# A change to a kernel

A Trainium2 kernel in raw Bass. Each change is traced through the code before it is run; then its result is given, and at the end why.

## The inputs

From the reference program:

~~~python
D_MODEL = 1024
BATCH = 1
SEQ = 256
DEPTH = 2
CHUNK = 64
Q_BLOCK = 128
N_A_LAYERS = DEPTH // 2
N_B_LAYERS = DEPTH - N_A_LAYERS
CONV_WIDTH = 31
N_HEADS = 8
QK_NOPE_DIM = 128
QK_ROPE_DIM = 64
QK_DIM = QK_NOPE_DIM + QK_ROPE_DIM
V_HEAD_DIM = 128
KV_LORA_RANK = D_MODEL // 4
Q_LORA_RANK = 3 * KV_LORA_RANK // 2
ROPE_THETA = 10000.0
SOFTMAX_SCALE = QK_DIM ** -0.5
N_GROUPS = 4
EXPERTS_PER_GROUP = 8
N_EXPERTS = N_GROUPS * EXPERTS_PER_GROUP
TOP_K_IN_GROUP = 2
D_EXPERT = D_MODEL // 2
EPS = 1e-6
MASK_VALUE = -1e30
kernel_name = "conv_mla_yoco_hier_moe_block"
_drawn_inputs = setup_inputs
def setup_inputs(seed: int = 0) -> dict:
    key = jax.random.key(seed)
    ks = iter(jax.random.split(key, 40))
    def nrm(shape, scale):
        return jax.random.normal(next(ks), shape, jnp.float32) * scale
    def gain(shape):
        return 1.0 + nrm(shape, 0.05)
    D, NA, NB, L = D_MODEL, N_A_LAYERS, N_B_LAYERS, DEPTH
    x = nrm((BATCH, SEQ, D), 1.0)
    offsets = jax.random.randint(next(ks), (BATCH, 1), 0, 64) * CHUNK
    positions = (jnp.arange(SEQ, dtype=jnp.int32)[None, :] + offsets).astype(jnp.int32)
    return {
        "x": x,
        "positions": positions,
        "a_norm_g": gain((NA, D)),
        "a_pw1_w": nrm((NA, D, 2 * D), D ** -0.5),
        "a_pw1_b": nrm((NA, 2 * D), 0.01),
        "a_dw_w": nrm((NA, CONV_WIDTH, D), CONV_WIDTH ** -0.5),
        "a_dw_b": nrm((NA, D), 0.01),
        "a_ln_g": gain((NA, D)),
        "a_ln_b": nrm((NA, D), 0.01),
        "a_pw2_w": nrm((NA, D, D), D ** -0.5),
        "a_pw2_b": nrm((NA, D), 0.01),
        "kv_norm_g": gain((D,)),
        "w_dkv": nrm((D, KV_LORA_RANK), D ** -0.5),
        "kv_latent_g": gain((KV_LORA_RANK,)),
        "w_kr": nrm((D, QK_ROPE_DIM), D ** -0.5),
        "w_ukv": nrm((KV_LORA_RANK, N_HEADS * (QK_NOPE_DIM + V_HEAD_DIM)), KV_LORA_RANK ** -0.5),
        "k_norm_g": gain((QK_DIM,)),
        "b_norm_g": gain((NB, D)),
        "w_dq": nrm((NB, D, Q_LORA_RANK), D ** -0.5),
        "q_latent_g": gain((NB, Q_LORA_RANK)),
        "w_uq": nrm((NB, Q_LORA_RANK, N_HEADS * QK_DIM), Q_LORA_RANK ** -0.5),
        "q_norm_g": gain((NB, QK_DIM)),
        "w_o": nrm((NB, N_HEADS * V_HEAD_DIM, D), (N_HEADS * V_HEAD_DIM) ** -0.5),
        "ffn_norm_g": gain((L, D)),
        "w_group": nrm((L, D, N_GROUPS), D ** -0.5),
        "b_group": nrm((L, N_GROUPS), 0.01),
        "w_router": nrm((L, D, N_EXPERTS), D ** -0.5),
        "b_router": nrm((L, N_EXPERTS), 0.01),
        "w_gate_up": nrm((L, N_EXPERTS, D, 2 * D_EXPERT), D ** -0.5),
        "w_down": nrm((L, N_EXPERTS, D_EXPERT, D), D_EXPERT ** -0.5),
    }
def setup_inputs(seed=0):
    import zlib
    import numpy as np
    out = dict(_drawn_inputs(seed))
    spreads = {}
    factors = {'a_pw1_b': 4.057,
     'a_ln_b': 4.956,
     'a_pw2_b': 2.751,
     'kv_latent_g': 2.836,
     'k_norm_g': 4.324,
     'b_norm_g': 3.982,
     'q_latent_g': 3.818,
     'q_norm_g': 3.104,
     'b_group': 3.074,
     'b_router': 3.521}
    for name, (base, spread) in spreads.items():
        noise = np.random.default_rng([zlib.crc32(name.encode()), seed]).standard_normal(out[name].shape)
        drawn = base * np.exp(spread * noise) if base else spread * noise
        out[name] = jnp.asarray(drawn.astype(out[name].dtype))
    for name, factor in factors.items():
        out[name] = (out[name] * factor).astype(out[name].dtype)
    return out
~~~

## The kernel

This version passes the check below. Parts that the changes do not touch are left out, as marked.

~~~python
from contextlib import ExitStack
import numpy as np
import concourse.bass as bass
from concourse import mybir
ALU = mybir.AluOpType
ACT = mybir.ActivationFunctionType
F32 = mybir.dt.float32
F32R = mybir.dt.float32r
I32 = mybir.dt.int32
AX_X = mybir.AxisListType.X
P = 128
EPS = 1e-6
NEG = 1e30
CAP = 64
# ... lines 15 to 17 left out
GROUPS = 4
SPLIT = 4
def trunk_kernel(nc: bass.Bass, a, out):
    _, S, D = a["x"].shape
    L, NE, _, FF2 = a["w_gate_up"].shape
    F = FF2 // 2
    TT = S // P
    KD = D // P
    KF = F // P
    CW = a["a_dw_w"].shape[1]
# ... lines 28 to 32 left out
    QK = a["k_norm_g"].shape[0]
# ... lines 34 to 37 left out
    NR = GROUPS + NE
    PASSES = -(-S // CAP)
    PAIRS = NE // 2
    HALF = 512
    assert TT == 2 and D == 2 * HALF and NOPE == P and DV == P and PAIR == P and KF * P == F and NE == 32
    with ExitStack() as ctx:
        def sb(name, shape, dt=F32):
            return ctx.enter_context(nc.sbuf_tensor(name, shape, dt))
        def sem(name):
            return ctx.enter_context(nc.semaphore(name))
        bank = [ctx.enter_context(nc.psum_tensor(f"bank{i}", [P, HALF], F32)) for i in range(8)]
        UNIT = 4 * D
# ... lines 50 to 56 stand in the diff
        o3 = o2 + (RQ // P) * H * QK
        w_dkvr_sb = ring[:, 0:o1].rearrange("p (k c) -> p k c", k=KD)
        w_dq_sb = ring[:, o1:o2].rearrange("p (k c) -> p k c", k=KD)
        w_uq_sb = ring[:, o2:o3].rearrange("p (k c) -> p k c", k=RQ // P)
        w_ukv_sb = ring[:, 3 * UNIT:4 * UNIT].rearrange("p (k c) -> p k c", k=RKV // P)
        w_o_sb = ring[:, 4 * UNIT:6 * UNIT].rearrange("p (k c) -> p k c", k=H)
        assert o3 <= 3 * UNIT
        h = sb("h", [P, TT, D])
        xn = sb("xn", [P, TT, D])
        xT = sb("xT", [P, KD, S])
        NC_ = PASSES * NE + 2
        ident = sb("ident", [P, P])
        upto = sb("upto", [P, P])
        ones = sb("ones", [P, P])
# ... lines 71 to 76 stand in the diff
        iota_i = sb("iota_i", [P, CAP], I32)
        iota = sb("iota", [P, CAP])
        iota_m = sb("iota_m", [P, CAP])
        wr = sb("wr", [P, L, KD, NR])
        br = sb("br", [P, L, NR])
        qk_gr = sb("qk_gr", [P, 2, ROPE])
        mask = sb("mask", [P, S])
# ... lines 84 to 92 left out
        rr = sb("rr", [P, 4])
        lg = sb("lg", [P, TT, NR])
        gmx = sb("gmx", [P, TT])
        gex = sb("gex", [P, TT, GROUPS])
# ... lines 97 to 102 left out
        oh1 = sb("oh1", [P, TT, NE])
        oh2 = sb("oh2", [P, TT, NE])
        mx1 = sb("mx1", [P, TT])
        mx2 = sb("mx2", [P, TT])
        eix = sb("eix", [P, TT])
        w1 = sb("w1", [P, TT])
        w2 = sb("w2", [P, TT])
        picked = sb("picked", [P, TT, NE])
        slot = sb("slot", [P, TT, NC_])
        gate = sb("gate", [P, TT, NC_])
        cmx = sb("cmx", [P, 4])
        npairs_i = sb("npairs_i", [P, 1], I32)
# ... lines 115 to 120 left out
        with ExitStack() as dense:
            def dense_sb(name, shape, dt=F32):
                return dense.enter_context(nc.sbuf_tensor(name, shape, dt))
            xT2 = dense_sb("xT2", [P, KD, S])
            arena = dense_sb("arena", [P, 16640])
        with ExitStack() as sparse:
            def moe_sb(name, shape, dt=F32):
                return sparse.enter_context(nc.sbuf_tensor(name, shape, dt))
            x_hi, x_lo = moe_sb("x_hi", [P, TT, D], F32R), moe_sb("x_lo", [P, TT, D], F32R)
            w_hi, w_lo = moe_sb("w_hi", [P, SPLIT, D], F32R), moe_sb("w_lo", [P, SPLIT, D], F32R)
            xs = moe_sb("xs", [P, 2, KD, PAIR], F32R)
            hs = moe_sb("hs", [P, 2, KF, PAIR], F32R)
            pick = moe_sb("pick", [P, TT, PAIR], F32R)
            hid = moe_sb("hid", [P, 2, KF, CAP])
# ... lines 135 to 141 stand in the diff
        def view(offset, *shape):
            n = int(np.prod(shape))
            v = arena[:, offset:offset + n]
            if len(shape) == 1:
                return v
# ... lines 147 to 155 stand in the diff
        pw2_b_row = view(7168, D)
        q_tok = view(0, TT, H * QK)
        q_h = q_tok.rearrange("p t (h c) -> p t h c", h=H)
        k_tok = view(3072, TT, H, NOPE)
        krh = view(5120, TT, H, ROPE)
        qrr = view(6144, TT, H, ROPE)
        v_tok = view(7168, TT, H, DV)
        kTn = view(9216, H, S)
# ... lines 164 to 183 left out
        row_loads = []
# ... lines 185 to 195 left out
        def col(name, k=0, n=1):
            return cols[:, spots[name] + k:spots[name] + k + n]
        def over(ap, n):
            return ap.unsqueeze(2).to_broadcast([P, ap.shape[1], n])
        def sc_junk(i, n):
            return arena[:, 9216 + i * HALF:9216 + i * HALF + n]
        def head_block(n):
# ... lines 203 to 205 left out
            return (dst[0:ROPE if rot else P, 4 * hg:4 * hg + 4, t * P:(t + 1) * P], rot,
                    col("k_gn") if kind == 0 else col("q_gn"))
        def prob_bank(n):
            return (6, 7, 0, 1, 2, 3)[n]
        def prob_block(n):
# ... lines 211 to 234 stand in the diff
        w_c, w_uq, w_ukv, w_o = sem("w_c"), sem("w_uq"), sem("w_ukv"), sem("w_o")
        ang_ready, trig = sem("ang_ready"), sem("trig")
        c_done, csq, crms_ready, cn_ready = sem("c_done"), sem("csq"), sem("crms_ready"), sem("cn_ready")
        ctr_done, cT_ready = sem("ctr_done"), sem("cT_ready")
        kvmm_done, kv_evac, qmm_done, q_evac = sem("kvmm_done"), sem("kv_evac"), sem("qmm_done"), sem("q_evac")
        kss_ready, krms_ready, k_ready = sem("kss_ready"), sem("krms_ready"), sem("k_ready")
        qss_ready, qrms_ready, q_ready = sem("qss_ready"), sem("qrms_ready"), sem("q_ready")
        hd_tr, hd_dve, hd_act = sem("hd_tr"), sem("hd_dve"), sem("hd_act")
        sc_done, smax_ready, exp_done, p_ready = sem("sc_done"), sem("smax_ready"), sem("exp_done"), sem("p_ready")
        ptr_done, pT_dve, pT_act = sem("ptr_done"), sem("pT_dve"), sem("pT_act")
        o_done, o_dve, o_act, wo_done = sem("o_done"), sem("o_dve"), sem("o_act"), sem("wo_done")
        out_done = sem("out_done")
        block = ctx.enter_context(nc.Block())
# ... lines 248 to 256 stand in the diff
                r0 = HALF if u % 3 == 1 else 0
                src = src[bass.ds(ex, 1), r0:r0 + HALF, :].rearrange("e (k p) c -> (e p) k c", p=P)
                sp.dma_start(unit_sb[u], src).then_inc(E[l][f"unit_in{u}"], 16)
            def experts(l, first):
                e = E[l]
# ... lines 262 to 268 stand in the diff
                    for u in range(6):
                        sp.wait_ge(e["lo_ready"], 24 * it - (24 - 4 * (u + 1)))
# ... lines 271 to 282 stand in the diff
            sp.dma_start(w_dkvr_sb[:, :, RKV:RKV + ROPE], a["w_kr"].rearrange("(k p) c -> p k c", p=P)).then_inc(w_c, 16)
            sp.dma_start(w_dq_sb, a["w_dq"][0].rearrange("(k p) c -> p k c", p=P)).then_inc(w_c, 16)
            sp.dma_start(w_uq_sb, a["w_uq"][0].rearrange("(k p) c -> p k c", p=P)).then_inc(w_uq, 16)
            sp.dma_start(w_ukv_sb, a["w_ukv"].rearrange("(k p) c -> p k c", p=P)).then_inc(w_ukv, 16)
            sp.dma_start(w_o_sb, a["w_o"][0].rearrange("(k p) c -> p k c", p=P)).then_inc(w_o, 16)
# ... lines 288 to 295 stand in the diff
            out_t = out[0].rearrange("(t p) d -> p t d", p=P)
            for j in range(4):
                tt, hf = j // 2, j % 2
                sp.wait_ge(h_ready[4], j + 1)
                sp.dma_start(out_t[:, tt, hf * HALF:(hf + 1) * HALF], h[:, tt, hf * HALF:(hf + 1) * HALF]).then_inc(out_done, 16)
            sp.wait_ge(out_done, 64)
        @block.gpsimd
        def _(pool):
            nc.gpsimd.memset(ident[:, :], 0.0).then_inc(zeroed, 1)
            nc.gpsimd.memset(upto[:, :], 1.0).then_inc(zeroed, 1)
            nc.gpsimd.memset(mask[:, :], 0.0).then_inc(zeroed, 1)
            nc.gpsimd.memset(both[:, :], 0.0).then_inc(zeroed, 1)
            pool.wait_ge(zeroed, 4)
            nc.gpsimd.affine_select(out=ident[:, :], in_=ident[:, :], compare_op=ALU.not_equal, fill=1.0, base=0,
                                    pattern=[[-1, P]], channel_multiplier=1).then_inc(const_ready, 1)
            nc.gpsimd.affine_select(out=upto[:, :], in_=upto[:, :], compare_op=ALU.is_ge, fill=0.0, base=0,
                                    pattern=[[1, P]], channel_multiplier=-1).then_inc(const_ready, 1)
            nc.gpsimd.memset(mask[0:CHUNK, S - CHUNK:S], -NEG).then_inc(const_ready, 1)
            nc.gpsimd.memset(ones[:, :], 1.0).then_inc(const_ready, 1)
            nc.gpsimd.memset(mean_w[:, :], 1.0 / D).then_inc(const_ready, 1)
            nc.gpsimd.memset(eps_c[:, :], EPS).then_inc(const_ready, 1)
            nc.gpsimd.memset(slot[:, :, :], -1.0).then_inc(const_ready, 1)
            nc.gpsimd.memset(gate[:, :, :], 0.0).then_inc(const_ready, 1)
            nc.gpsimd.iota(iota_i[:, :], pattern=[[1, CAP]], base=0, channel_multiplier=0).then_inc(const_ready, 1)
            for half in range(2):
                nc.gpsimd.affine_select(out=both[:, :], in_=both[:, :], compare_op=ALU.not_equal, fill=1.0, base=-half * CAP,
                                        pattern=[[-1, CAP]], channel_multiplier=1).then_inc(const_ready, 1)
                pool.wait_ge(const_ready, 10 + half)
            nc.gpsimd.memset(u_sb[:, :, 0:PAD], 0.0).then_inc(u_zero, 1)
            pool.wait_ge(small_in, 16)
# ... lines 326 to 341 stand in the diff
            act.dma_start(pw2_b_row, a["a_pw2_b"].to_broadcast([P, D])).then_inc(small_in, 16)
            for l in range(L):
                act.dma_start(wr[:, l, :, 0:GROUPS], a["w_group"][l].rearrange("(k p) g -> p k g", p=P)).then_inc(small2_in, 16)
                act.dma_start(wr[:, l, :, GROUPS:NR], a["w_router"][l].rearrange("(k p) g -> p k g", p=P)).then_inc(small2_in, 16)
                act.dma_start(br[:, l, 0:GROUPS], a["b_group"][l:l + 1].to_broadcast([P, GROUPS])).then_inc(small2_in, 16)
                act.dma_start(br[:, l, GROUPS:NR], a["b_router"][l:l + 1].to_broadcast([P, NE])).then_inc(small2_in, 16)
            act.dma_start(qk_gr[:, 0, :], a["k_norm_g"][NOPE:QK].unsqueeze(0).to_broadcast([P, ROPE])).then_inc(small2_in, 16)
            act.dma_start(qk_gr[:, 1, :], a["q_norm_g"][0:1, NOPE:QK].to_broadcast([P, ROPE])).then_inc(small2_in, 16)
            act.dma_start(inv_freq[:, :], a["inv_freq"].to_broadcast([P, HR])).then_inc(small2_in, 16)
            act.dma_start(pos_i[:, :], a["positions"][0].rearrange("(t p) -> p t", p=P), allow_slow_non_contiguous=True).then_inc(small2_in, 16)
            def norm(i):
                for t in range(TT):
                    if i == 0:
                        act.wait_ge(x_in, 16)
                        act.wait_ge(const_ready, 11)
                    else:
                        act.wait_ge(h_ready[i], 2 * t + 2)
                    nc.scalar.activation(xn[:, t, :], h[:, t, :], ACT.Square,
                                         accum_out=ss[:, t:t + 1]).then_inc(ssq, 1)
                act.wait_ge(ssq, 2 * i + 2)
# ... lines 362 to 373 stand in the diff
            act.wait_ge(var_done, 1)
            nc.scalar.activation(std_t, bank[1][:, 0:S], ACT.Sqrt, bias=eps_c[:, :]).then_inc(lstd_ready, 1)
            for m in range(KD):
                act.wait_ge(dn_ready, m + 1)
                nc.scalar.activation(cv[:, m, :], cv[:, m, :], ACT.Silu, scale=col("ln_g", m), bias=col("ln_b", m)).then_inc(c_ready, 1)
            def experts(l):
                e = E[l]
# ... lines 381 to 392 stand in the diff
                        if c % 4 == 0:
                            act.wait_ge(e[f"unit_in{c // 4}"], 16 * it + 16)
                        act.wait_ge(e["chunk_free"], 24 * it + c + 1)
                        nc.scalar.copy(w_hi[:, c % SPLIT, :], raw[:, c, :]).then_inc(e["hi_ready"], 1)
                def out_of(banks, dst, wait, n, done):
                    act.wait_ge(e[wait], n)
                    nc.scalar.copy(dst[:, 0:HALF], bank[banks][:, :])
                    nc.scalar.copy(dst[:, HALF:D], bank[banks + 1][:, :]).then_inc(e[done], 1)
                def silu(n):
                    act.wait_ge(e["sum_done"], n)
                    nc.scalar.activation(sil[:, :, :], bank[0][:, 0:KF * CAP].rearrange("p (k c) -> p k c", k=KF),
                                         ACT.Silu).then_inc(e["silu_done"], 1)
                def tokens_high(n):
                    act.wait_ge(e["xtr_done"], n)
                    for b in range(2):
                        ins = nc.scalar.copy(xs[:, :, 4 * b:4 * b + 4, 0:CAP].rearrange("p s k c -> p k s c"),
                                             bank[4 + b][:, :].rearrange("p (k s c) -> p k s c", k=4, s=2))
# ... lines 410 to 415 stand in the diff
                    high(it, 4, 11)
                    out_of(0, u_rows, "chunk_free", SPLIT + 24 * it + 8, "u_ready")
# ... lines 418 to 422 left out
                    out_of(0, u_rows, "chunk_free", SPLIT + 24 * it + 20, "u_ready")
# ... lines 424 to 427 left out
                    nc.scalar.copy(pwT[:, :, :].rearrange("p s t -> p (s t)"), bank[1][:, :]).then_inc(e["pwT_ready"], 1)
# ... lines 429 to 434 left out
            nc.scalar.activation(cos[:, :, :], ang[:, :, :], ACT.Sin, scale=0.5).then_inc(trig, 1)
            for b in range(4):
                act.wait_ge(xT_ready, 8 + b + 1)
                t, kh = b // 2, b % 2
                for j in range(4):
                    k = 4 * kh + j
                    ins = nc.scalar.activation(xT2[:, k, t * P:(t + 1) * P], bank[b][:, j * P:(j + 1) * P], ACT.Copy,
                                               scale=col("b_norm_g", k))
# ... lines 443 to 451 left out
            nc.scalar.activation(rms[:, 0:2], ss[:, 0:2], ACT.Sqrt, scale=1.0 / RKV, bias=eps_c[:, :]).then_inc(crms_ready, 1)
            nc.scalar.activation(rms[:, 2:4], ss[:, 2:4], ACT.Sqrt, scale=1.0 / RQ, bias=eps_c[:, :]).then_inc(crms_ready, 1)
            for i in range(2 * 4):
# ... lines 455 to 458 left out
                nc.scalar.copy(v_tok[:, t, 2 * ch:2 * ch + 2, :], src[:, :, 1, :]).then_inc(kv_evac, 1)
            for i, (ready, got) in enumerate(((kss_ready, krms_ready), (qss_ready, qrms_ready))):
                act.wait_ge(ready, 1)
                nc.scalar.activation(r_h[:, i, :], ss_h[:, i, :], ACT.Sqrt, scale=1.0 / QK, bias=eps_c[:, :]).then_inc(got, 1)
            for n in range(1, 16, 2):
                act.wait_ge(hd_tr, n + 1)
                dst, rot, g = head_block(n)
                if rot:
                    nc.scalar.copy(dst, bank[n % 8][0:ROPE, :].rearrange("p (h q) -> p h q", h=4)).then_inc(hd_act, 1)
                else:
                    nc.scalar.activation(dst, bank[n % 8][:, :].rearrange("p (h q) -> p h q", h=4), ACT.Copy,
                                         scale=g).then_inc(hd_act, 1)
# ... lines 471 to 476 left out
            for n in range(1, 6, 2):
                act.wait_ge(ptr_done, n + 1)
                nc.scalar.copy(prob_block(n), bank[prob_bank(n)][:, :].rearrange("p (a q) -> p a q", a=4)).then_inc(pT_act, 1)
# ... lines 480 to 486 left out
        def _(pe):
            pe.wait_ge(const_ready, 11)
            pe.wait_ge(rows_in, 16 * (len(row_loads) + 1))
# ... lines 490 to 494 left out
            def norm(i):
                for b in range(4):
                    t, kh = b // 2, b % 2
                    pe.wait_ge(xn_ready, 2 * i + t + 1)
                    for j in range(4):
                        k = 4 * kh + j
                        ins = nc.tensor.transpose(bank[b][:, j * P:(j + 1) * P], xn[:, t, k * P:(k + 1) * P], ident[:, :])
                    ins.then_inc(tr_done, 1)
            norm(0)
# ... lines 504 to 520 stand in the diff
            ins.then_inc(mean_done, 1)
            for m in range(KD):
                pe.wait_ge(sq_ready, m + 1)
                ins = nc.tensor.matmul(bank[1][:, 0:S], mean_w[:, :], xT[:, m, :], start=(m == 0), stop=(m == KD - 1))
            ins.then_inc(var_done, 1)
            pe.wait_ge(w_pw2, 16)
            pe.wait_ge(u_ready, KD)
# ... lines 528 to 535 left out
            def experts(l):
                e = E[l]
                norm(1 + 2 * l)
                if l == 0:
                    pe.wait_ge(small2_in, 16 * (4 * L + 4))
                pe.wait_ge(xT_ready, 4 * (2 + 2 * l))
                for t in range(TT):
# ... lines 543 to 555 stand in the diff
                        for i, (t, part) in enumerate(((0, x_hi), (0, x_lo), (1, x_hi), (1, x_lo))):
                            ins = nc.tensor.matmul(bank[4 + b][:, :], pick[:, t, :], part[:, t, b * HALF:(b + 1) * HALF],
                                                   start=(i == 0), stop=(i == 3))
# ... lines 559 to 574 left out
                def add_parts(n):
                    pe.wait_ge(e["u_ready"], n)
# ... lines 577 to 580 left out
                def scatter(j, it, added, base):
# ... lines 582 to 587 left out
                    for s in range(2):
                        ins = nc.tensor.matmul(bank[6 + j % 2][:, :], pwT[:, s, t * P:(t + 1) * P],
                                               y_rows[:, s, hf * HALF:(hf + 1) * HALF], start=(s == 0), stop=(s == 1))
                    ins.then_inc(e["s_done"], 1)
                def gates_across(n):
                    pe.wait_ge(e["pw_ready"], n)
                    for s in range(2):
# ... lines 595 to 604 stand in the diff
                    pe.wait_ge(e["pwT_ready"], it + 1)
                    rows_times(it, xs[:, 0, :, :], 0, 8, 0)
                    scatter(0, it, e["s_added"], 4 * it)
# ... lines 608 to 721 left out
        def _(dve):
            dve_n = [0]
            V = nc.vector
            def link(ins):
                dve_n[0] += 1
                ins.then_inc(dve_step, 1)
# ... lines 728 to 734 stand in the diff
            dve.wait_ge(cols_ready, 1)
            def norm(i, g):
# ... lines 737 to 746 stand in the diff
                for b in range(4):
                    t, kh = b // 2, b % 2
                    dve.wait_ge(tr_done, 4 * i + b + 1)
                    dst = xT[:, 4 * kh:4 * kh + 4, t * P:(t + 1) * P]
                    src = bank[b][:, :].rearrange("p (k q) -> p k q", k=4)
                    if g is None:
                        V.tensor_copy(dst, src).then_inc(xT_ready, 1)
                    else:
# ... lines 755 to 772 stand in the diff
                V.tensor_tensor(cv[:, m, :], cv[:, m, :], bank[0][:, 0:S], ALU.subtract).then_inc(diff_ready, 1)
            dve.wait_ge(lstd_ready, 1)
            link(V.reciprocal(rstd_t, std_t))
            for m in range(KD):
                V.tensor_tensor(cv[:, m, :], cv[:, m, :], rstd_t, ALU.mult).then_inc(dn_ready, 1)
            dve.wait_ge(hb_ready, 2)
            for j in range(4):
                t, hf = j // 2, j % 2
                dve.wait_ge(pw2_done, j + 1)
                V.tensor_tensor(h[:, t, hf * HALF:(hf + 1) * HALF], bank[4 + j][:, :], h[:, t, hf * HALF:(hf + 1) * HALF],
                                ALU.add).then_inc(h_ready[1], 1)
            def experts(l):
# ... lines 785 to 798 stand in the diff
                link(V.tensor_tensor(geq[:, :, :], iota_m[:, 0:G].unsqueeze(1).to_broadcast([P, TT, G]), over(gix[:, :], G), ALU.is_equal))
                link(V.tensor_scalar(geq[:, :, :], geq[:, :, :], NEG, -NEG, ALU.mult, ALU.add))
                link(V.tensor_tensor(em[:, :, :].rearrange("p t (g x) -> p t g x", g=G),
                                     lg[:, :, G:NR].rearrange("p t (g x) -> p t g x", g=G),
                                     geq[:, :, :].unsqueeze(3).to_broadcast([P, TT, G, EG]), ALU.add))
                im = iota_m[:, 0:NE].unsqueeze(1).to_broadcast([P, TT, NE])
                for mx, oh in ((mx1, oh1), (mx2, oh2)):
                    link(V.tensor_reduce(mx[:, :], em[:, :, :], AX_X, ALU.max))
                    link(V.tensor_tensor(eeq[:, :, :], em[:, :, :], over(mx[:, :], NE), ALU.is_equal))
                    link(V.tensor_tensor(eeq[:, :, :], eeq[:, :, :], im, ALU.mult))
                    link(V.tensor_reduce(eix[:, :], eeq[:, :, :], AX_X, ALU.min))
                    link(V.tensor_tensor(oh[:, :, :], im, over(eix[:, :], NE), ALU.is_equal))
# ... lines 811 to 822 stand in the diff
                link(V.tensor_tensor(w2[:, :], w1[:, :], w2[:, :], ALU.mult))
                link(V.tensor_tensor(oh1[:, :, :], oh1[:, :, :], over(w1[:, :], NE), ALU.mult))
                link(V.tensor_tensor(oh2[:, :, :], oh2[:, :, :], over(w2[:, :], NE), ALU.mult))
# ... lines 826 to 832 stand in the diff
                link(ins)
                link(V.tensor_reduce(cmx[:, 0:1], bank[5][:, 2 * NE:3 * NE], AX_X, ALU.max))
# ... lines 835 to 841 stand in the diff
                        V.tensor_tensor(w_lo[:, c % SPLIT, :], raw[:, c, :], w_hi[:, c % SPLIT, :],
                                        ALU.subtract).then_inc(e["lo_ready"], 1)
                def one_hot(n):
                    for s in range(2):
                        for t in range(TT):
                            ins = V.tensor_scalar(pick[:, t, s * CAP:(s + 1) * CAP], iota[:, :],
# ... lines 848 to 864 left out
                def hidden(n, s):
# ... lines 866 to 869 left out
                    V.tensor_copy(hs[:, s, :, 0:CAP], hid[:, s, :, :]).then_inc(e["h_hi"], 1)
                    dve.wait_ge(e["h_hi"], n)
                    V.tensor_tensor(hs[:, s, :, CAP:PAIR], hid[:, s, :, :], hs[:, s, :, 0:CAP], ALU.subtract).then_inc(e["hs_ready"], 1)
                def add_scattered(j, it, added):
                    t, hf = j // 2, j % 2
                    dve.wait_ge(e["s_done"], 4 * it + 1 + j)
                    V.tensor_tensor(h[:, t, hf * HALF:(hf + 1) * HALF], bank[6 + j % 2][:, :],
# ... lines 877 to 889 stand in the diff
                    low(it, 0, 10)
                    add_scattered(0, it, e["s_added"])
                    low(it, 10, 11)
# ... lines 893 to 910 left out
            dve.wait_ge(small2_in, 16 * (4 * L + 4))
# ... lines 912 to 931 left out
            for t in range(TT):
                V.tensor_scalar(ckv_n[:, t, :], bank[4 + t][:, 0:RKV], rr[:, t:t + 1], None, ALU.mult).then_inc(cn_ready, 1)
                V.tensor_copy(kr_raw[:, t, :], bank[4 + t][:, RKV:RKV + ROPE])
                V.tensor_scalar(cq_n[:, t, :], bank[6 + t][:, 0:RQ], rr[:, 2 + t:3 + t], None, ALU.mult).then_inc(cn_ready, 1)
            for n, (dst, b, g, w) in enumerate(((ckvT, 0, "kv_latent_g", 2), (cqT[:, 0:2, :], 1, "q_latent_g", 2),
                                                (cqT[:, 2:3, :], 2, "q_latent_g", 1))):
                dve.wait_ge(ctr_done, n + 1)
                V.tensor_tensor(dst, bank[b][:, 0:w * S].rearrange("p (k q) -> p k q", k=w),
                                over(col(g, 2 if n == 2 else 0, w), S), ALU.mult).then_inc(cT_ready, 1)
# ... lines 941 to 972 left out
            for i in range(6):
                t, ch = i // 3, i % 3
                dve.wait_ge(qmm_done, i + 1)
                V.tensor_copy(q_tok[:, t, ch * HALF:(ch + 1) * HALF], bank[i % 4][:, :]).then_inc(q_evac, 1)
# ... lines 977 to 999 left out
            scale = float(QK) ** -0.5
# ... lines 1001 to 1014 left out
            for t in range(TT):
# ... lines 1016 to 1018 left out
                V.tensor_tensor(s, s, over(sinv[:, t, :], (t + 1) * P), ALU.mult).then_inc(p_ready, 1)
# ... lines 1020 to 1027 left out
            for j in range(4):
                t, hf = j // 2, j % 2
                dve.wait_ge(wo_done, j + 1)
                V.tensor_tensor(h[:, t, hf * HALF:(hf + 1) * HALF], bank[j][:, :], h[:, t, hf * HALF:(hf + 1) * HALF],
                                ALU.add).then_inc(h_ready[3], 1)
# ... lines 1033 to 1056 left out
~~~

## The check

Each version is built for the chip and then run in the instruction-level simulator with its race detector on. The run must end, and the outputs must be finite and agree with the reference within bounds. A version can fail by a data race, a semaphore race, a deadlock, NaN or inf, wrong values, a read of memory that it has not written, or a refusal by the build. The simulator fills memory that was never written with NaN and refuses most reads of bytes that still belong to an earlier tile.

## Change 1, to the kernel above

~~~diff
--- before.py
+++ after.py
@@ -50,7 +50,7 @@
         ring = sb("ring", [P, 6 * UNIT])
         raw = ring[:, :].rearrange("p (c n) -> p c n", n=D)
         unit_sb = [ring[:, u * UNIT:(u + 1) * UNIT].rearrange("p (k c) -> p k c", k=4) for u in range(6)]
-        pw1_sb = [ring[:, u * UNIT:(u + 1) * UNIT].rearrange("p (k c) -> p k c", k=KD) for u in range(4)]
+        pw1_sb = [ring[:, i * UNIT // 2:(i + 1) * UNIT // 2].rearrange("p (k c) -> p k c", k=KD) for i in range(KD)]
         pw2_sb = ring[:, 4 * UNIT:6 * UNIT].rearrange("p (k c) -> p k c", k=KD)
         o1 = KD * (RKV + ROPE)
         o2 = o1 + KD * RQ
@@ -71,6 +71,7 @@
         both = sb("both", [P, CAP])
         mean_w = sb("mean_w", [P, P])
         eps_c = sb("eps_c", [P, 1])
+        warm = sb("warm", [P, 1])
         rows = sb("rows", [P, P])
         cols = sb("cols", [P, P])
         dwT = sb("dwT", [P, KD, CW])
@@ -135,7 +136,6 @@
             sil = moe_sb("sil", [P, KF, CAP])
             pw = moe_sb("pw", [P, 2, TT, PAIR])
             pwT = moe_sb("pwT", [P, 2, S])
-            gain = moe_sb("gain", [P, D])
         xg = xn[:, 0, :]
         u_rows = xn[:, 1, :]
         y_rows = xT[:, :, :].rearrange("p k c -> p (k c)").rearrange("p (s d) -> p s d", s=2)
@@ -147,9 +147,13 @@
             if len(shape) == 2:
                 return v.rearrange("p (a b) -> p a b", b=shape[1])
             return v.rearrange("p (a b c) -> p a b c", b=shape[1], c=shape[2])
+        gain = view(15360, D)
         u_sb = view(0, KD, PAD + S)
         cv = view(2560, KD, S)
         sg = view(4608, 2, S)
+        N_PE = 2
+        def diag(i):
+            return view(8192 + i * P, P) if i < 56 else xT2[:, :, :].rearrange("p k c -> p (k c)")[:, (i - 56) * P:(i - 55) * P]
         std_t = view(5120, S)
         rstd_t = view(5376, S)
         dw_rows = view(6144, D)
@@ -211,24 +215,27 @@
             if n < 2:
                 return pT0[:, 4 * n:4 * n + 4, :]
             return pT1[:, 2 * (n - 2):2 * (n - 2) + 2, :, :].rearrange("p h k q -> p (h k) q")
-        x_in, w_pw1 = sem("x_in"), [sem(f"w_pw1_{i}") for i in range(4)]
+        x_in, w_pw1 = sem("x_in"), [sem(f"w_pw1_{i}") for i in range(KD)]
         w_pw2 = sem("w_pw2")
         rows_in, small_in, small2_in = sem("rows_in"), sem("small_in"), sem("small2_in")
-        zeroed, const_ready, const_f = sem("zeroed"), sem("const_ready"), sem("const_f")
+        zeroed, const_ready = sem("zeroed"), sem("const_ready")
         cols_tr, cols_ready = sem("cols_tr"), sem("cols_ready")
-        dve_step, act_step = sem("dve_step"), sem("act_step")
+        dve_step = sem("dve_step")
         ssq, rms_ready, xn_ready, tr_done, xT_ready = sem("ssq"), sem("rms_ready"), sem("xn_ready"), sem("tr_done"), sem("xT_ready")
         h_ready = [sem(f"h_ready{i}") for i in range(5)]
         xT2_ready = sem("xT2_ready")
         pw1_done, sg_ready, u_ready, u_zero = sem("pw1_done"), sem("sg_ready"), sem("u_ready"), sem("u_zero")
+        tap_done, diag_ready, pe_conv_done = sem("tap_done"), sem("diag_ready"), sem("pe_conv_done")
         conv_done, mean_done, diff_ready = sem("conv_done"), sem("mean_done"), sem("diff_ready")
         sq_ready, var_done, lstd_ready, dn_ready = sem("sq_ready"), sem("var_done"), sem("lstd_ready"), sem("dn_ready")
         c_ready, pw2_done, hb_ready = sem("c_ready"), sem("pw2_done"), sem("hb_ready")
+        gain_in, xh_ready, xsplit_ready, logits_done = sem("gain_in"), sem("xh_ready"), sem("xsplit_ready"), sem("logits_done")
+        gexp_in, gexp_ready, eexp_in, eexp_ready = sem("gexp_in"), sem("gexp_ready"), sem("eexp_in"), sem("eexp_ready")
+        mask_ready, pos_done, npairs_ready = sem("mask_ready"), sem("pos_done"), sem("npairs_ready")
         E = []
         for l in range(L):
             E.append({n: sem(f"{n}_{l}") for n in (
-                "gain_in", "xh_ready", "xsplit_ready", "logits_done", "gexp_in", "gexp_ready", "eexp_in", "eexp_ready", "mask_ready",
-                "pos_done", "npairs_ready", "unit_in0", "unit_in1", "unit_in2", "unit_in3", "unit_in4", "unit_in5",
+                "unit_in0", "unit_in1", "unit_in2", "unit_in3", "unit_in4", "unit_in5",
                 "chunk_free", "hi_ready", "lo_ready", "pick_ready", "pw_ready", "g_done", "xg_ready", "xtr_done", "xhi_ready",
                 "xs_ready", "u_ready", "sum_done", "silu_done", "h_prod", "h_hi", "hs_ready", "y_ready",
                 "pwtr_done", "pwT_ready", "s_done", "s_added")})
@@ -248,9 +255,11 @@
         @block.sync
         def _(sp):
             sp.dma_start(h[:, :, :], a["x"][0].rearrange("(t p) d -> p t d", p=P)).then_inc(x_in, 16)
+            sp.wait_ge(rows_in, 16 * (len(row_loads) + 1))
             pw1 = a["a_pw1_w"][0].rearrange("(k p) c -> p k c", p=P)
-            for i, c0 in enumerate((0, D, HALF, D + HALF)):
-                sp.dma_start(pw1_sb[i], pw1[:, :, c0:c0 + HALF]).then_inc(w_pw1[i], 16)
+            for i in range(KD):
+                c0 = (i % 2) * D + (i // 2) * 2 * P
+                sp.dma_start(pw1_sb[i], pw1[:, :, c0:c0 + 2 * P]).then_inc(w_pw1[i], 16)
             sp.dma_start(pw2_sb, a["a_pw2_w"][0].rearrange("(k p) c -> p k c", p=P)).then_inc(w_pw2, 16)
             def unit_dma(l, u, ex):
                 src = a["w_gate_up"][l] if u % 3 < 2 else a["w_down"][l]
@@ -262,7 +271,7 @@
                 for u in range(6):
                     first(u)
                     unit_dma(l, u, u // 3)
-                sp.wait_ge(e["npairs_ready"], 1)
+                sp.wait_ge(npairs_ready, l + 1)
                 n_pairs = sp.value_load(npairs_i[0:1, 0:1], min_val=PAIRS, max_val=PAIRS * PASSES)
                 with sp.Fori(1, n_pairs) as it:
                     ex = (it % PAIRS) * 2
@@ -271,12 +280,11 @@
                         unit_dma(l, u, ex + u // 3)
                 return n_pairs
             def first_after_conv(u):
-                if u == 0:
-                    sp.wait_ge(pw1_done, 4)
-                if u == 2:
-                    sp.wait_ge(pw1_done, 8)
+                if u < 4:
+                    sp.wait_ge(pw1_done, 2 * (u + 1))
                 if u == 4:
                     sp.wait_ge(pw2_done, 4)
+            sp.dma_start(gain, a["ffn_norm_g"][0:1].to_broadcast([P, D])).then_inc(gain_in, 16)
             n0 = experts(0, first_after_conv)
             sp.wait_ge(E[0]["lo_ready"], 24 * n0)
             sp.dma_start(w_dkvr_sb[:, :, 0:RKV], a["w_dkv"].rearrange("(k p) c -> p k c", p=P)).then_inc(w_c, 16)
@@ -288,8 +296,8 @@
             def first_after_attention(u):
                 if u == 0:
                     sp.wait_ge(qmm_done, 6)
-                if u == 3:
                     sp.wait_ge(kvmm_done, 8)
+                    sp.dma_start(gain, a["ffn_norm_g"][1:2].to_broadcast([P, D])).then_inc(gain_in, 16)
                 if u == 4:
                     sp.wait_ge(wo_done, 4)
             experts(1, first_after_attention)
@@ -326,16 +334,8 @@
             pool.wait_ge(xn_ready, 2)
             for t in range(TT):
                 nc.gpsimd.tensor_tensor(h[:, t, :], h[:, t, :], pw2_b_row, ALU.add).then_inc(hb_ready, 1)
-            for l in range(L):
-                pool.wait_ge(h_ready[1 + 2 * l], 4)
-                nc.gpsimd.dma_start(gain[:, :], a["ffn_norm_g"][l:l + 1].to_broadcast([P, D])).then_inc(E[l]["gain_in"], 16)
         @block.scalar
         def _(act):
-            act_n = [0]
-            def link(ins):
-                act_n[0] += 1
-                ins.then_inc(act_step, 1)
-                act.wait_ge(act_step, act_n[0])
             for r, n, ap in row_loads:
                 act.dma_start(rows[r:r + n, :], ap).then_inc(rows_in, 16)
             act.dma_start(dw_rows[0:CW, :], a["a_dw_w"][0]).then_inc(rows_in, 16)
@@ -362,12 +362,18 @@
                 nc.scalar.activation(rms[:, 0:2], ss[:, 0:2], ACT.Sqrt, scale=1.0 / D, bias=eps_c[:, :]).then_inc(rms_ready, 1)
             norm(0)
             act.wait_ge(cols_ready, 1)
+            diags = iter(range(N_PE * CW))
             for m in range(KD):
                 act.wait_ge(pw1_done, m + 1)
                 if m >= 2:
                     act.wait_ge(u_ready, m - 1)
                 nc.scalar.activation(sg[:, m % 2, :], bank[4 + m % 4][:, S:2 * S], ACT.Sigmoid,
                                      bias=col("pw1_b", KD + m)).then_inc(sg_ready, 1)
+                if m in (1, 3, 5):
+                    for _ in range(-(-N_PE * CW // 3)):
+                        if (i := next(diags, None)) is not None:
+                            nc.scalar.activation(diag(i), ident[:, :], ACT.Copy,
+                                                 scale=dwT[:, KD - N_PE + i // CW, i % CW:i % CW + 1]).then_inc(diag_ready, 1)
             for m in range(KD):
                 act.wait_ge(diff_ready, m + 1)
                 nc.scalar.activation(xT[:, m, :], cv[:, m, :], ACT.Square).then_inc(sq_ready, 1)
@@ -381,12 +387,12 @@
                 norm(1 + 2 * l)
                 for t in range(TT):
                     act.wait_ge(xn_ready, 2 * (1 + 2 * l) + t + 1)
-                    nc.scalar.copy(x_hi[:, t, :], xn[:, t, :]).then_inc(e["xh_ready"], 1)
-                act.wait_ge(e["gexp_in"], 1)
-                nc.scalar.activation(gex[:, :, :], gex[:, :, :], ACT.Exp).then_inc(e["gexp_ready"], 1)
-                act.wait_ge(e["eexp_in"], 1)
-                nc.scalar.activation(w2[:, :], w2[:, :], ACT.Exp).then_inc(e["eexp_ready"], 1)
-                act.wait_ge(e["npairs_ready"], 1)
+                    nc.scalar.copy(x_hi[:, t, :], xn[:, t, :]).then_inc(xh_ready, 1)
+                act.wait_ge(gexp_in, l + 1)
+                nc.scalar.activation(gex[:, :, :], gex[:, :, :], ACT.Exp).then_inc(gexp_ready, 1)
+                act.wait_ge(eexp_in, l + 1)
+                nc.scalar.activation(w2[:, :], w2[:, :], ACT.Exp).then_inc(eexp_ready, 1)
+                act.wait_ge(npairs_ready, l + 1)
                 n_pairs = act.value_load(npairs_i[0:1, 0:1], min_val=PAIRS, max_val=PAIRS * PASSES)
                 def high(it, first, last):
                     for c in range(first, last):
@@ -410,6 +416,7 @@
                     ins.then_inc(e["xhi_ready"], 1)
                 out_of(4, xg, "g_done", 1, "xg_ready")
                 tokens_high(1)
+                nc.scalar.activation(warm[:, :], eps_c[:, :], ACT.Silu)
                 with act.Fori(0, n_pairs) as it:
                     high(it, 0, 4)
                     out_of(2, y_rows[:, 1, :], "chunk_free", SPLIT + 24 * it, "y_ready")
@@ -504,17 +511,25 @@
             pe.wait_ge(cols_ready, 1)
             pe.wait_ge(xT_ready, 4)
             for m in range(KD):
-                if m % 4 == 0:
-                    pe.wait_ge(w_pw1[2 * (m // 4)], 16)
-                    pe.wait_ge(w_pw1[2 * (m // 4) + 1], 16)
+                if m % 2 == 0:
+                    pe.wait_ge(w_pw1[m], 16)
+                    pe.wait_ge(w_pw1[m + 1], 16)
                 if m >= 4:
                     pe.wait_ge(u_ready, m - 3)
                 for part in range(2):
                     for k in range(KD):
                         ins = nc.tensor.matmul(bank[4 + m % 4][:, part * S:(part + 1) * S],
-                                               pw1_sb[2 * (m // 4) + part][:, k, (m % 4) * P:(m % 4 + 1) * P],
+                                               pw1_sb[2 * (m // 2) + part][:, k, (m % 2) * P:(m % 2 + 1) * P],
                                                xT[:, k, :], start=(k == 0), stop=(k == KD - 1))
                 ins.then_inc(pw1_done, 1)
+            for i in range(N_PE * CW):
+                m, w = KD - N_PE + i // CW, i % CW
+                if w == 0:
+                    pe.wait_ge(u_ready, m + 1)
+                pe.wait_ge(diag_ready, i + 1)
+                ins = nc.tensor.matmul(bank[2 + i // CW][:, 0:S], diag(i), u_sb[:, m, w:w + S], start=(w == 0), stop=(w == CW - 1))
+                if w == CW - 1:
+                    ins.then_inc(pe_conv_done, 1)
             for m in range(KD):
                 pe.wait_ge(conv_done, m + 1)
                 ins = nc.tensor.matmul(bank[0][:, 0:S], mean_w[:, :], cv[:, m, :], start=(m == 0), stop=(m == KD - 1))
@@ -543,13 +558,13 @@
                     for k in range(KD):
                         ins = nc.tensor.matmul(bank[4][:, t * CAP:t * CAP + NR], xT[:, k, t * P:(t + 1) * P], wr[:, l, k, :],
                                                start=(k == 0), stop=(k == KD - 1))
-                ins.then_inc(e["logits_done"], 1)
-                pe.wait_ge(e["mask_ready"], 1)
+                ins.then_inc(logits_done, 1)
+                pe.wait_ge(mask_ready, l + 1)
                 nc.tensor.matmul(bank[5][:, 0:NE], upto[:, :], picked[:, 0, :], start=True, stop=True)
                 nc.tensor.matmul(bank[5][:, NE:2 * NE], ones[:, :], picked[:, 0, :], start=True, stop=False)
                 nc.tensor.matmul(bank[5][:, NE:2 * NE], upto[:, :], picked[:, 1, :], start=False, stop=True)
                 nc.tensor.matmul(bank[5][:, 2 * NE:3 * NE], ones[:, :], picked[:, 0, :], start=True, stop=False)
-                nc.tensor.matmul(bank[5][:, 2 * NE:3 * NE], ones[:, :], picked[:, 1, :], start=False, stop=True).then_inc(e["pos_done"], 1)
+                nc.tensor.matmul(bank[5][:, 2 * NE:3 * NE], ones[:, :], picked[:, 1, :], start=False, stop=True).then_inc(pos_done, 1)
                 def gather(n):
                     pe.wait_ge(e["pick_ready"], n)
                     for b in range(2):
@@ -595,10 +610,10 @@
                         for t in range(TT):
                             ins = nc.tensor.transpose(bank[1][:, (2 * s + t) * P:(2 * s + t + 1) * P], pw[:, s, t, :], ident[:, :])
                     ins.then_inc(e["pwtr_done"], 1)
-                pe.wait_ge(e["xsplit_ready"], 2)
+                pe.wait_ge(xsplit_ready, 2 * l + 2)
                 gather(1)
                 tokens_across(1)
-                pe.wait_ge(e["npairs_ready"], 1)
+                pe.wait_ge(npairs_ready, l + 1)
                 n_pairs = pe.value_load(npairs_i[0:1, 0:1], min_val=PAIRS, max_val=PAIRS * PASSES)
                 with pe.Fori(0, n_pairs) as it:
                     pe.wait_ge(e["xs_ready"], it + 1)
@@ -728,7 +743,7 @@
                 dve.wait_ge(dve_step, dve_n[0])
             dve.wait_ge(const_ready, 11)
             link(V.tensor_copy(iota[:, :], iota_i[:, :]))
-            V.tensor_scalar(iota_m[:, :], iota[:, :], -float(CAP), None, ALU.add).then_inc(const_f, 1)
+            V.tensor_scalar(iota_m[:, :], iota[:, :], -float(CAP), None, ALU.add)
             dve.wait_ge(cols_tr, 1)
             V.tensor_copy(cols[:, 0:N_ROWS], bank[7][:, 0:N_ROWS])
             V.tensor_copy(dwT[:, :, :], bank[7][:, P:P + KD * CW].rearrange("p (m w) -> p m w", m=KD)).then_inc(cols_ready, 1)
@@ -737,10 +752,10 @@
                 dve.wait_ge(rms_ready, i + 1)
                 link(V.reciprocal(rr[:, 0:2], rms[:, 0:2]))
                 if g is None:
-                    dve.wait_ge(E[i // 2]["gain_in"], 16)
+                    dve.wait_ge(gain_in, 16 * (i // 2 + 1))
                 for t in range(TT):
                     if g is None:
-                        V.scalar_tensor_tensor(out=xn[:, t, :], in0=h[:, t, :], scalar=rr[:, t:t + 1], in1=gain[:, :],
+                        V.scalar_tensor_tensor(out=xn[:, t, :], in0=h[:, t, :], scalar=rr[:, t:t + 1], in1=gain,
                                                op0=ALU.mult, op1=ALU.mult).then_inc(xn_ready, 1)
                     else:
                         V.tensor_scalar(xn[:, t, :], h[:, t, :], rr[:, t:t + 1], None, ALU.mult).then_inc(xn_ready, 1)
@@ -755,18 +770,36 @@
                         V.tensor_tensor(dst, src, over(col(g, 4 * kh, 4), P), ALU.mult).then_inc(xT_ready, 1)
             norm(0, "a_norm_g")
             dve.wait_ge(u_zero, 1)
-            for m in range(KD):
+            def glu(m):
                 dve.wait_ge(sg_ready, m + 1)
                 V.scalar_tensor_tensor(out=u_sb[:, m, PAD:PAD + S], in0=bank[4 + m % 4][:, 0:S], scalar=col("pw1_b", m),
                                        in1=sg[:, m % 2, :], op0=ALU.add, op1=ALU.mult).then_inc(u_ready, 1)
-                dve.wait_ge(u_ready, m + 1)
-                link(V.tensor_scalar(cv[:, m, :], u_sb[:, m, 0:S], dwT[:, m, 0:1], col("dw_b", m), ALU.mult, ALU.add))
-                for w in range(1, CW):
-                    ins = V.scalar_tensor_tensor(out=cv[:, m, :], in0=u_sb[:, m, w:w + S], scalar=dwT[:, m, w:w + 1],
-                                                 in1=cv[:, m, :], op0=ALU.mult, op1=ALU.add)
-                    if w < CW - 1:
-                        link(ins)
-                ins.then_inc(conv_done, 1)
+            taps, last_tap = 0, {}
+            for m0 in range(0, KD - N_PE, 2):
+                glu(m0)
+                glu(m0 + 1)
+                dve.wait_ge(u_ready, m0 + 2)
+                for w in range(CW):
+                    if m0 == KD - N_PE - 2 and w == 12:
+                        for m in range(KD - N_PE, KD):
+                            glu(m)
+                    for m in (m0, m0 + 1):
+                        if w == 0:
+                            ins = V.tensor_scalar(cv[:, m, :], u_sb[:, m, 0:S], dwT[:, m, 0:1], col("dw_b", m), ALU.mult, ALU.add)
+                        else:
+                            dve.wait_ge(tap_done, last_tap[m])
+                            ins = V.scalar_tensor_tensor(out=cv[:, m, :], in0=u_sb[:, m, w:w + S], scalar=dwT[:, m, w:w + 1],
+                                                         in1=cv[:, m, :], op0=ALU.mult, op1=ALU.add)
+                        if w < CW - 1:
+                            ins.then_inc(tap_done, 1)
+                            taps += 1
+                            last_tap[m] = taps
+                        else:
+                            ins.then_inc(conv_done, 1)
+            for i in range(N_PE):
+                m = KD - N_PE + i
+                dve.wait_ge(pe_conv_done, i + 1)
+                V.tensor_scalar(cv[:, m, :], bank[2 + i][:, 0:S], col("dw_b", m), None, ALU.add).then_inc(conv_done, 1)
             dve.wait_ge(mean_done, 1)
             dve.wait_ge(conv_done, KD)
             for m in range(KD):
@@ -785,14 +818,14 @@
                 e = E[l]
                 norm(1 + 2 * l, None)
                 for t in range(TT):
-                    dve.wait_ge(e["xh_ready"], t + 1)
-                    V.tensor_tensor(x_lo[:, t, :], xn[:, t, :], x_hi[:, t, :], ALU.subtract).then_inc(e["xsplit_ready"], 1)
+                    dve.wait_ge(xh_ready, 2 * l + t + 1)
+                    V.tensor_tensor(x_lo[:, t, :], xn[:, t, :], x_hi[:, t, :], ALU.subtract).then_inc(xsplit_ready, 1)
                 G = GROUPS
-                dve.wait_ge(e["logits_done"], 1)
+                dve.wait_ge(logits_done, l + 1)
                 link(V.tensor_tensor(lg[:, :, :], bank[4][:, 0:TT * CAP].rearrange("p (t c) -> p t c", t=TT)[:, :, 0:NR],
                                      br[:, l, :].unsqueeze(1).to_broadcast([P, TT, NR]), ALU.add))
                 link(V.tensor_reduce(gmx[:, :], lg[:, :, 0:G], AX_X, ALU.max))
-                V.tensor_tensor(gex[:, :, :], lg[:, :, 0:G], over(gmx[:, :], G), ALU.subtract).then_inc(e["gexp_in"], 1)
+                V.tensor_tensor(gex[:, :, :], lg[:, :, 0:G], over(gmx[:, :], G), ALU.subtract).then_inc(gexp_in, 1)
                 link(V.tensor_tensor(geq[:, :, :], lg[:, :, 0:G], over(gmx[:, :], G), ALU.is_equal))
                 link(V.tensor_tensor(geq[:, :, :], geq[:, :, :], iota_m[:, 0:G].unsqueeze(1).to_broadcast([P, TT, G]), ALU.mult))
                 link(V.tensor_reduce(gix[:, :], geq[:, :, :], AX_X, ALU.min))
@@ -811,12 +844,12 @@
                     if mx is mx1:
                         link(V.scalar_tensor_tensor(out=em[:, :, :], in0=oh[:, :, :], scalar=-2 * NEG, in1=em[:, :, :],
                                                     op0=ALU.mult, op1=ALU.add))
-                V.tensor_tensor(picked[:, :, :], oh1[:, :, :], oh2[:, :, :], ALU.add).then_inc(e["mask_ready"], 1)
-                V.tensor_tensor(w2[:, :], mx2[:, :], mx1[:, :], ALU.subtract).then_inc(e["eexp_in"], 1)
-                dve.wait_ge(e["gexp_ready"], 1)
+                V.tensor_tensor(picked[:, :, :], oh1[:, :, :], oh2[:, :, :], ALU.add).then_inc(mask_ready, 1)
+                V.tensor_tensor(w2[:, :], mx2[:, :], mx1[:, :], ALU.subtract).then_inc(eexp_in, 1)
+                dve.wait_ge(gexp_ready, l + 1)
                 link(V.tensor_reduce(gsm[:, :], gex[:, :, :], AX_X, ALU.add))
                 link(V.reciprocal(gw[:, :], gsm[:, :]))
-                dve.wait_ge(e["eexp_ready"], 1)
+                dve.wait_ge(eexp_ready, l + 1)
                 link(V.tensor_scalar(w1[:, :], w2[:, :], 1.0, None, ALU.add))
                 link(V.reciprocal(w1[:, :], w1[:, :]))
                 link(V.tensor_tensor(w1[:, :], w1[:, :], gw[:, :], ALU.mult))
@@ -826,7 +859,7 @@
                 link(V.tensor_tensor(oh1[:, :, :], oh1[:, :, :], oh2[:, :, :], ALU.add))
                 for q in range(PASSES):
                     V.tensor_copy(gate[:, :, q * NE:(q + 1) * NE], oh1[:, :, :])
-                dve.wait_ge(e["pos_done"], 1)
+                dve.wait_ge(pos_done, l + 1)
                 link(V.tensor_tensor(eeq[:, :, :], bank[5][:, 0:TT * NE].rearrange("p (t x) -> p t x", t=TT), picked[:, :, :], ALU.mult))
                 for q in range(PASSES):
                     ins = V.tensor_scalar(slot[:, :, q * NE:(q + 1) * NE], eeq[:, :, :], -1.0 - q * CAP, None, ALU.add)
@@ -835,7 +868,7 @@
                 for q in range(1, PASSES):
                     link(V.tensor_scalar(cmx[:, q:q + 1], cmx[:, 0:1], q * CAP + 0.5, float(PAIRS), ALU.is_ge, ALU.mult))
                 link(V.tensor_reduce(cmx[:, 0:1], cmx[:, 1:PASSES], AX_X, ALU.add))
-                V.tensor_scalar(npairs_i[:, :], cmx[:, 0:1], float(PAIRS), None, ALU.add).then_inc(e["npairs_ready"], 1)
+                V.tensor_scalar(npairs_i[:, :], cmx[:, 0:1], float(PAIRS), None, ALU.add).then_inc(npairs_ready, 1)
                 def low(it, first, last):
                     for c in range(first, last):
                         dve.wait_ge(e["hi_ready"], 24 * it + c + 1)
@@ -877,13 +910,13 @@
                                     h[:, t, hf * HALF:(hf + 1) * HALF], ALU.add).then_inc(added, 1)
                 dve.wait_ge(dve_step, dve_n[0])
                 one_hot(0)
-                dve.wait_ge(e["logits_done"], 1)
+                dve.wait_ge(logits_done, l + 1)
                 V.memset(y_rows[:, 0, :], 0.0).then_inc(e["y_ready"], 1)
                 V.memset(pwT[:, :, :], 0.0).then_inc(e["pwT_ready"], 1)
                 V.memset(bank[2][:, :], 0.0)
                 V.memset(bank[3][:, :], 0.0)
                 V.memset(sil[:, 0, 0:1], 0.0).then_inc(e["chunk_free"], SPLIT)
-                dve.wait_ge(e["npairs_ready"], 1)
+                dve.wait_ge(npairs_ready, l + 1)
                 n_pairs = dve.value_load(npairs_i[0:1, 0:1], min_val=PAIRS, max_val=PAIRS * PASSES)
                 tokens_low(1)
                 with dve.Fori(0, n_pairs) as it:
~~~

### Trace

1. Hunks in order.
 - `pw1_sb`: 8 pieces of half a UNIT in `ring`.
 - New `warm` [P,1].
 - `gain` leaves the sparse group and becomes `view(15360, D)`. `diag(i)` is new, in arena and `xT2`.
 - Semaphores: `w_pw1` becomes 8; `const_f` and `act_step` go; `tap_done`, `diag_ready`, `pe_conv_done` arrive; eleven per-layer names become global.
 - SP: waits for `rows_in`, issues 8 pw1 loads, uses new release counts, issues the gain DMAs.
 - Pool: loses the gain DMAs.
 - ACT: loses `link`, gains 62 diag writes, a Silu into `warm`, and `l + 1` counts.
 - PE: new pw1 indexing, 62 diagonal matmuls into banks 2 and 3, new counts.
 - DVE: `glu` split out, two interleaved tap chains, bias adds from banks 2 and 3, new counts.

2. pw1 pieces. UNIT = 4096, so piece i is ring[2048i : 2048(i+1)], viewed as 8 x 256. `c0 = (i % 2) * D + (i // 2) * 2 * P` gives 0, 1024, 256, 1280, ..., 768, 1792. PE reads piece `2 * (m // 2) + part`, columns (m%2)*128. For m=0, pieces 0/1 give columns 0 and 1024. For m=3, pieces 2/3 at 128 give 384 and 1408. For m=7, pieces 6/7 give 896 and 1920. Those are the value and gate columns of block m. Waits on `w_pw1[m]` and `w_pw1[m + 1]` at even m cover exactly these pieces, each on its own semaphore to 16.

3. Is the ring released too soon? Unit u covers pieces 2u and 2u+1, read by m=2u and 2u+1. `sp.wait_ge(pw1_done, 2 * (u + 1))` gives 2, 4, 6, 8 for u=0..3. The Trainium skill's TensorE page says matmuls complete in program order and an increment on the last one is sound. Units 4 and 5 hold pw2 and wait for `pw2_done` 4. Closed.

4. SP's new `rows_in` wait: ACT issues the row loads and dw_rows at its start with no dependence on SP. The wait is for the full total, so partial DMA completions cannot meet it. No cycle.

5. Arena sizes. u_sb is 8 x (PAD+256); with the 31-tap window, PAD = 30 gives 2288, below 2560. cv is 2560..4608, sg ..5120, std/rstd ..5632, dw_rows 6144..7168, pw2_b_row 7168..8192. diag 0..55 occupy 8192..15360. diag 56..61 occupy xT2[0:768]. gain is 15360..16384, inside 16640. None of the printed convolution buffers overlap.

6. Does gain overlap sparse tensors? Sparse elements: x_hi+x_lo 4096, w_hi+w_lo 8192 (12288), xs 2048 (14336), hs 1024 (15360), pick 256, hid 512, sil 256 (16384), pw 512, pwT 512: 17408. Gain in the same stack region begins at xT2's 2048 + 15360 = 17408. It starts exactly where pwT ends, where the old gain stood. Closed by that sum.

7. Gain timing. Layer 0's DMA goes to otherwise idle bytes early, and DVE waits `gain_in` 16. Layer 1's DMA follows `qmm_done` 6 and `kvmm_done` 8, long after norm(1). Does attention still use 15360..16384 then? The views at lines 164 to 183 are left out. Printed attention views reach 9216 + 2048 = 11264. ckvT (2x256) and cqT (3x256) total 1280 = 16640 - 15360, which fits their lying there, with both last readers covered by these two waits. The deciding offsets are unseen; no printed line shows a conflict. DVE waits 32 for layer 1, and the second DMA is ordered after the first was consumed.

8. Moving the kv wait to u=0 can delay at most units 0 to 2. The attention weights were issued before it, so kvmm needs nothing later from SP.

9. ACT diagonals. `-(-N_PE * CW // 3)` = 21; at m=1, 3, 5 there are 21, 21 and 20 writes: 62. Scale is dwT block 6 + i//31, tap i%31, readable after `cols_ready`; ident after `const_ready` 11. Copy with a per-partition scale times identity gives diag(w). As lhsT its transpose is itself, so the product is w[p]*u[p], tap w against `u_sb[:, m, w:w + S]`, matching the DVE formula.

10. Can the handshake cycle? DVE runs glu 0,1; taps 0,1; glu 2,3; taps; glu 4,5; twelve tap rounds of 4,5; glu 6,7. ACT m=6 needs `u_ready` 5 and m=7 needs 6: both met by glu 4,5. PE m=7 needs `u_ready` 4. The sg slot m%2 is rewritten only after glu(m-2). PE convolution then waits for `u_ready` 7 and 8 and diag 1..62, none depending on PE afterwards. DVE's `pe_conv_done` waits come after it issued glu 7. No cycle.

11. Tap chains. w=0: m=0 gives tap 1, m=1 tap 2. w=1: m=0 waits 1 and becomes 3; m=1 waits 2 and becomes 4. The last round w=30 waits for w=29's count and increments `conv_done`. For group 0, w=29 gives 59 and 60; group 2 starts at 61. Could a later tap satisfy an earlier wait? All increments come from DVE, whose queue is strict FIFO per the skill's PSUM page, so count n is the nth tap. Each in-place read of cv has its semaphore wait; the skill's VectorE page says the DRAIN does not make a same-engine read-after-write safe. The u_sb read is covered by `u_ready` m0+2.

12. PSUM banks 2 and 3. Their last use was the norm(0) transposes, evacuated before PE's `xT_ready` 4. Each bank holds one group, started at w=0 and stopped at w=30. DVE reads bank 2 after count 1 while PE may write bank 3: different banks. `conv_done` reaches 7 and 8 in order, after 1..6, so the mean matmul's waits match. PE reads the zero pad through u_ready, which follows DVE's `u_zero` wait. Bias is added once, as `col("dw_b", m)`.

13. diag bytes are later overwritten by sparse tensors and xT2. Those writes follow h_ready[1], hence pw2, which sits behind these matmuls on PE. Ordered.

14. Global counts. `xh_ready` waits 1,2 then 3,4; `xsplit_ready` 2 then 4; `gain_in` 16 then 32; others l+1. Layer 1's increments follow the attention phase, or for `gain_in` its `qmm_done` 6 and `kvmm_done` 8, and these follow every layer-0 waiter; SP's own npairs wait precedes its second gain DMA, needed before layer 1's npairs. No early satisfaction.

15. Removed names: no printed line still uses `const_f`, `act_step` or ACT's `link`. iota_m is written without an increment, but DVE reads it only after later DVE instructions were waited on. `warm` is only written, from a written eps_c; it is itself 4 bytes a partition, while the dense group (18688) still sets the shared maximum. Semaphore names: +4 +3 -2 +11 -22, a fall.

16. The forecast is a pass. The riskiest new access is the layer 1 gain DMA into the arena tail, closed as far as printed by `sp.wait_ge(kvmm_done, 8)` after `qmm_done` 6. Next is the interleaved tap chain, closed by `dve.wait_ge(tap_done, last_tap[m])`. The remaining doubt is the unseen attention layout.

Verdict before the run: it passes the check (chance of passing: 85 in 100).

### Result

The version passed the check.

## Why change 1 passed

A near version failed with a data race:

~~~text
RaceCondition: Single-core race (core 0)
READ(arena) without proper synchronization with prior op WRITE(arena) which is DVE instruction #73, but this READ is only synchronized with DVE instructions through #72.
[cut]
~~~

From that version to this one:

~~~diff
--- before.py
+++ after.py
@@ -775,5 +775,5 @@
                 V.scalar_tensor_tensor(out=u_sb[:, m, PAD:PAD + S], in0=bank[4 + m % 4][:, 0:S], scalar=col("pw1_b", m),
                                        in1=sg[:, m % 2, :], op0=ALU.add, op1=ALU.mult).then_inc(u_ready, 1)
-            taps = 0
+            taps, last_tap = 0, {}
             for m0 in range(0, KD - N_PE, 2):
                 glu(m0)
@@ -788,5 +788,5 @@
                             ins = V.tensor_scalar(cv[:, m, :], u_sb[:, m, 0:S], dwT[:, m, 0:1], col("dw_b", m), ALU.mult, ALU.add)
                         else:
-                            dve.wait_ge(tap_done, taps - 1)
+                            dve.wait_ge(tap_done, last_tap[m])
                             ins = V.scalar_tensor_tensor(out=cv[:, m, :], in0=u_sb[:, m, w:w + S], scalar=dwT[:, m, w:w + 1],
                                                          in1=cv[:, m, :], op0=ALU.mult, op1=ALU.add)
@@ -794,4 +794,5 @@
                             ins.then_inc(tap_done, 1)
                             taps += 1
+                            last_tap[m] = taps
                         else:
                             ins.then_inc(conv_done, 1)
~~~

The likeliest place to break is the end of each interleaved pair of tap chains. Every tap after the first of its chain reads and rewrites `cv[:, m, :]`, and the skill's VectorE page says the DRAIN does not make a same-engine read-after-write safe, so each of these taps needs a wait or an explicit drain covering its own chain's previous tap.

In the first pair, rounds w=0 to 29 raise `tap_done` to 60; the last writes are 59 for block 0 and 60 for block 1. Round w=30 increments `conv_done` instead, so `taps` stays at 60. `dve.wait_ge(tap_done, last_tap[m])` waits for 59, then 60.

The near version's `taps - 1` is right while each tap advances the count: 1, 2, and so on. At w=30 it gives 59 for both blocks, one short for block 1. The message fits: by the printed lines 13 DVE instructions precede the first tap (4 setup, 7 in `norm(0)`, 2 `glu`), so tap 60 is #73 and tap 59 is #72, exactly the write missed and the last one covered. It does not name the reader; likely it is block 1's w=30 tap.

The deciding rule, that even on one engine (here VectorE) a dependent read must be covered by a wait or an explicit drain, rests on the message and that page. The page also says one intervening DVE op removed the stale read it measured, and block 0's last tap stands between here; the near version on a chip is not run.

The trace in hindsight. The forecast was right. Step 11 decided it: it counted 59 and 60 at w=29 and had w=30 wait for them, though it did not dwell on the count standing still in that round. Step 7 rested on left-out attention views and guessed where ckvT and cqT lie; it also passed over `sc_junk`, whose reach depends on an `i` not printed. Steps 5 and 6 rested on PAD = 30 and on the allocator's stacking order. The pass settles, for the simulator, step 7's doubt about the second gain load; it does not confirm the guessed layout.

To carry over. When dependent chains on one engine are interleaved under a shared count, check the final round, where the increment goes to another semaphore: a wait derived from the running count can then miss one chain's latest write.
